# A change to a kernel

A Trainium2 kernel in raw Bass. Each change is traced through the code before it is run; then its result is given, and at the end why.

## The inputs

From the reference program:

~~~python
D_MODEL = 1024
BATCH = 1
SEQ = 1024
DEPTH = 1
DEC_BATCH = 8
DEC_SEQ = 1
PAST_LEN = 512
PAGE_SIZE = 128
HEAD_DIM = 64
DIL_GROUPS = ((128, 1), (512, 4), (2048, 16))
HEADS_PER_GROUP = 4
N_ATTN_HEADS = HEADS_PER_GROUP * len(DIL_GROUPS)
ATTN_W = N_ATTN_HEADS * HEAD_DIM
ATTN_OUT_W = HEADS_PER_GROUP * HEAD_DIM
STRIDE_STEPS = 128
CHUNK = 128
SG_GROUPS = 4
SG_GROUP_W = 128
SG_W = SG_GROUPS * SG_GROUP_W
D_FF = -(-8 * D_MODEL // (3 * 256)) * 256
IN_W = 3 * ATTN_W + 2 * SG_W + 2 * D_MODEL
EPS = 1e-6
SCALE = HEAD_DIM ** -0.5
NEG = -1e30
kernel_name = 'gated_dilated_attn_gmlp_decoder_step'
_drawn_inputs = setup_inputs
def setup_inputs(seed: int = 0) -> dict:
    key = jax.random.key(seed)
    ks = jax.random.split(key, 24)
    f32 = jnp.float32
    def nrm(k, shape, scale):
        return jax.random.normal(k, shape, f32) * scale
    def gain(k, shape):
        return 1.0 + 0.05 * jax.random.normal(k, shape, f32)
    cache_len = [min(w, PAST_LEN) for (w, _) in DIL_GROUPS]
    return {
        'x_prompt': nrm(ks[0], (BATCH, SEQ, D_MODEL), 1.0),
        'x_sample': nrm(ks[1], (DEC_BATCH, DEC_SEQ, D_MODEL), 1.0),
        'cache_win0': nrm(ks[2], (DEPTH, DEC_BATCH, cache_len[0], 2, HEADS_PER_GROUP, HEAD_DIM), 1.0),
        'cache_win1': nrm(ks[3], (DEPTH, DEC_BATCH, cache_len[1], 2, HEADS_PER_GROUP, HEAD_DIM), 1.0),
        'cache_win2': nrm(ks[4], (DEPTH, DEC_BATCH, cache_len[2], 2, HEADS_PER_GROUP, HEAD_DIM), 1.0),
        'g_mix_pre': gain(ks[5], (DEPTH, D_MODEL)),
        'g_mix_post': gain(ks[6], (DEPTH, D_MODEL)),
        'g_ffn_pre': gain(ks[7], (DEPTH, D_MODEL)),
        'g_ffn_post': gain(ks[8], (DEPTH, D_MODEL)),
        'w_in': nrm(ks[9], (DEPTH, D_MODEL, IN_W), D_MODEL ** -0.5),
        'ln_v_g': gain(ks[10], (DEPTH, SG_W)),
        'ln_v_b': nrm(ks[11], (DEPTH, SG_W), 0.02),
        'w_sg': nrm(ks[12], (DEPTH, SG_GROUPS, CHUNK, CHUNK), 0.5 * CHUNK ** -0.5),
        'b_sg': 1.0 + nrm(ks[13], (DEPTH, SG_GROUPS, CHUNK), 0.1),
        'w_proj_attn': nrm(ks[14], (DEPTH, ATTN_OUT_W, D_MODEL), ATTN_OUT_W ** -0.5),
        'w_proj_sg': nrm(ks[15], (DEPTH, SG_W, D_MODEL), SG_W ** -0.5),
        'w_out': nrm(ks[16], (DEPTH, D_MODEL, D_MODEL), D_MODEL ** -0.5),
        'w_gate': nrm(ks[17], (DEPTH, D_MODEL, D_FF), D_MODEL ** -0.5),
        'w_up': nrm(ks[18], (DEPTH, D_MODEL, D_FF), D_MODEL ** -0.5),
        'w_down': nrm(ks[19], (DEPTH, D_FF, D_MODEL), D_FF ** -0.5),
    }
def setup_inputs(seed=0):
    import zlib
    import numpy as np
    out = dict(_drawn_inputs(seed))
    spreads = {}
    factors = {'ln_v_b': 2.759}
    for name, (base, spread) in spreads.items():
        noise = np.random.default_rng([zlib.crc32(name.encode()), seed]).standard_normal(out[name].shape)
        drawn = base * np.exp(spread * noise) if base else spread * noise
        out[name] = __import__('jax').numpy.asarray(drawn.astype(out[name].dtype))
    for name, factor in factors.items():
        out[name] = (out[name] * factor).astype(out[name].dtype)
    return out
~~~

## The kernel

This version passes the check below. Parts that the changes do not touch are left out, as marked.

~~~python
from contextlib import ExitStack
import concourse.bass as bass
from concourse import mybir
ALU = mybir.AluOpType
ACT = mybir.ActivationFunctionType
F32 = mybir.dt.float32
F32R = mybir.dt.float32r
BF16 = mybir.dt.bfloat16
I32 = mybir.dt.int32
P = 128
D = 1024
KD = D // P
SEQ = 1024
NS = 8
NT = SEQ + NS
# ... lines 16 to 40 left out
FG = 4
ROUNDS = KF // FG
RG = (0, 3 * P, 6 * P)
NG = (3 * P, 3 * P, NT - 6 * P)
# ... lines 45 to 59 left out
class Steps:
    def __init__(self, eng, sem):
        self.eng, self.sem, self.n, self.term = eng, sem, 0, 0
    def mark(self, ins):
        ins.then_inc(self.sem, 1)
        self.n += 1
    def link(self, ins):
        ins.then_inc(self.sem, 1)
        self.n += 1
        self.eng.wait_ge(self.sem, self.term + self.n)
# ... lines 70 to 74 left out
def build(nc, A, O):
    ctx = ExitStack()
    sem = lambda name: ctx.enter_context(nc.semaphore(name))
    base = (nc.sbuf_base + 31) // 32 * 32
    RB = KD * NT * 4
    R = [base + RB * i for i in range(5)]
    W = base + 5 * RB
    R4 = base + 4 * RB
    X = R4 + RB
    W = nc.sbuf_usable_end // 32 * 32 - 6 * 4096
    XEND = W
    def at(name, shape, dt, off):
        n = 4 if dt in (F32, F32R, I32) else 2
        for s in shape[1:]:
            n *= s
        assert off + n <= nc.sbuf_usable_end, (name, off, n)
        return nc.alloc_sbuf_tensor_at(name, shape, dt, offset=off), off + (n + 31) // 32 * 32
    with ctx:
        w_raw = [at(f"w_raw{i}", [P, 8 * P], F32, W + 4096 * i)[0] for i in range(2)]
        w_hi = [at(f"w_hi{i}", [P, 8 * P], F32R, W + 4096 * (2 + i))[0] for i in range(2)]
        w_lo = [at(f"w_lo{i}", [P, 8 * P], F32R, W + 4096 * (4 + i))[0] for i in range(2)]
        h_hi, _ = at("h_hi", [P, KD, NT], F32R, R[0])
        h_lo, _ = at("h_lo", [P, KD, NT], F32R, R[1])
        xn, _ = at("xn", [P, 8, D], F32, R[0])
        oa_lo, _o = at("oa_lo", [P, 2, NT], F32R, R[3])
        p67, _o = at("p67", [P, 2, NT], F32, _o)
        f_hi = [at(f"f_hi{g}", [P, KD, NG[g]], F32R, R[1] + 4 * KD * RG[g])[0] for g in range(3)]
        mb, _ = at("mb", [P, KD, NT], F32, R[2])
        m_hi, _ = at("m_hi", [P, KD, NT], F32R, R[2])
        a_hi, _o = at("a_hi", [P, FG, NT], F32R, R[2])
        a_lo, _ = at("a_lo", [P, FG, NT], F32R, _o)
        d_hi = [at(f"d_hi{i}", [P, 8 * P], F32R, R[2] + 2 * NT * 4 + 4096 * i)[0] for i in range(2)]
        d_lo = [at(f"d_lo{i}", [P, 8 * P], F32R, R[2] + (FG + 2) * NT * 4 + 4096 * i)[0] for i in range(2)]
        uv, _ = at("uv", [P, 8, NT], F32, R[3])
        ob_hi, _o = at("ob_hi", [P, 4, NT], F32R, R[3])
        ob_lo, _ = at("ob_lo", [P, 4, NT], F32R, _o)
        m_lo, _ = at("m_lo", [P, KD, NT], F32R, R[4])
        y2, _ = at("y2", [P, KD, NT], F32, R[4])
        g_pre, _o = at("g_pre", [P, D], F32, R[2])
        lnvg, _o = at("lnvg", [P, SGW], F32, _o)
        lnvb, _o = at("lnvb", [P, SGW], F32, _o)
        bsg, _o = at("bsg", [P, 4, P], F32, _o)
        wsg, _o = at("wsg", [P, 4, P], F32, _o)
        wsT, _o = at("wsT", [P, 4, P], F32, _o)
        vc, _o = at("vc", [P, 4, P], F32, _o)
        vt, _o = at("vt", [P, SGW], F32, _o)
        mixt, _o = at("mixt", [P, 4, P], F32, _o)
        w00, _o = at("w00", [NS, 8], F32, _o)
        vw, _o = at("vw", [NS, SGW], F32, _o)
        iot, _o = at("iot", [P, 256], I32, _o)
        iom, _o = at("iom", [P, 256], I32, _o)
        gpack, _o = at("gpack", [KD, P], F32, _o)
        assert _o <= R[3]
        oaT, _o = at("oaT", [P, 2, NT], F32, R[3])
        pr_at = _o
        pr, _o = at("pr", [P, 2, 768], F32, _o)
        prT_at = _o
        prT, _o = at("prT", [P, 2, 6, P], F32, _o)
        ob, _o = at("ob", [P, 2, 8, P], F32, _o)
        gt, _o = at("gt", [P, 2, TG], F32, _o)
        assert _o <= R[4]
        srow, _ = at("srow", [4, SEQ], F32, prT_at)
        wb, _ = at("wb", [P, 2, 8, P], F32, pr_at)
        cv, _o = at("cv", [P, 24, 256], F32, R[3] + 2 * NT * 4)
        assert _o <= R[4]
        qk, _o = at("qk", [P, 6, NT], F32, R4)
        vtok, _o = at("vtok", [P, 24, P], F32, _o)
        kst, _ = at("kst", [P, 13, P], F32, _o)
        vT, _o = at("vT", [P, GROUPS, NT], F32, _o)
        VTO = _o + 256
        ga, _o = at("ga", [P, 6, NT], F32, R4)
        oa_hi, _ = at("oa_hi", [P, 2, NT], F32R, _o)
        qb = [at(f"qb{i}", [P, AW], F32, _o + 4 * AW * i)[0] for i in range(2)]
        kraw, _ = at("kraw", [P, 8, 256], F32, R4 + 4 * NT * 4)
        _o += 4 * AW * 2
        assert _o <= X
        f_lo = [at(f"f_lo{g}", [P, KD, NG[g]], F32R, R[3] + 4 * KD * RG[g])[0] for g in range(3)]
        xin = [at(f"xin{i}", [P, D], F32, R4 + 4096 * i)[0] for i in range(8)]
        xins, _ = at("xins", [P, D], F32, X)
        m_far, _o = at("m_far", [P, 2, 256], BF16, XEND - 3648)
        sqkv, _o = at("sqkv", [P, 2, 9, NS], F32, _o)
        st_at, _o = at("st_at", [P, 2, 8, 4], F32, _o)
        mx, _o = at("mx", [P, 2, 2], F32, _o)
        sn, _o = at("sn", [P, 8, 4], F32, _o)
        wt, _o = at("wt", [P, 4, 8, 2], F32, _o)
        ident, _o = at("ident", [P, P], F32, _o)
        gains, _o = at("gains", [P, KD], F32, _o)
        stat, _o = at("stat", [P, 64], F32, _o)
        assert _o <= XEND and XEND - 3648 >= VTO, (_o, XEND)
        kq, _o = at("kq", [P, 2, 256], F32, X)
        ov, _ = at("ov", [P, 2, 256], F32, X)
        qz, _o = at("qz", [P, 2, 3, NS, 2], F32, _o)
        sst, _o = at("sst", [P, 2, 96], F32, _o)
        ssr, _o = at("ssr", [32, 320], F32, _o)
        spT, _o = at("spT", [P, 6, 32], F32, _o)
        smask, _o = at("smask", [32, 3, NS], F32, _o)
        svt, _o = at("svt", [NS, 3, 2, 256], F32, _o)
        qtok, _o = at("qtok", [NS, GROUPS, 256], F32, _o)
        qb.append(at("qb2", [P, AW], F32, _o)[0])
        assert _o <= XEND - 3648
        xs, _o = at("xs", [P, D], F32, X)
# ... lines 176 to 181 stand in the diff
        t1a, _ = at("t1a", [P, D], F32, last1)
        t1b, _ = at("t1b", [P, D], F32, last1 + 4 * KD * NG[2] - 4096)
        t3a, _ = at("t3a", [P, D], F32, last3)
        t3b, _ = at("t3b", [P, D], F32, last3 + 4096)
        tb = [(tA, tB, t1b), (t3a, t3b, t1a), (tA, tB, t1b)]
        tz = [at(f"tz{i}", [P, D], F32, R[1] + 4096 * i)[0] for i in range(3)]
        two = [nc.alloc_psum_tensor(name, [P, 1024], F32) for name in ("bank", "bankC", "psAB", "psT")]
        half = [[x[:, 512 * i:512 * i + 512] for i in range(2)] for x in two]
        bank, psT = [half[0][0], half[0][1], half[1][0]], half[3]
# ... lines 191 to 194 left out
        psY = [bank, [psA, psB, psC]]
        psZ = [psT, psR]
        psZ = [psZ[t % 2] for t in range(7)] + [bank[0:2], [bank[2], psC]]
        psZ2 = [two[3 - t % 2] for t in range(7)] + two[0:2]
        gbank = bank[0:2]
        psS = [[psA, psB], [psC, bank[2]]]
        q_rows = nc.dram_tensor("q_rows", (NS, AW), F32).ap()
        w_in_s = [sem(f"w_landed{i}") for i in range(2)]
        w_hi_s, w_lo_s = sem("w_hi_done"), sem("w_lo_done")
        full = [sem(f"bank_full{i}") for i in range(3)]
        free = [sem(f"bank_free{i}") for i in range(3)]
        dve_s, act_s, pool_s = sem("dve_step"), sem("act_step"), sem("pool_step")
        x_in = [sem(f"x_landed{i}") for i in range(9)]
        eps_s = sem("eps_written")
        gpre_in, small_in, gains_in = sem("g_pre_landed"), sem("small_landed"), sem("gains_landed")
        ident_s, masks_s, gains_t, gains_s = sem("ident_done"), sem("masks_done"), sem("gains_turned"), sem("gains_done")
        x_sq, x_v, x_sd, x_h, x_t, x_hi, x_lo = [sem("x_" + s) for s in (
            "squared", "var", "sd", "scaled", "turned", "hi", "lo")]
        uv_s = sem("uv_copied")
        tril_s, ws_t, ws_c = sem("w_sg_masked"), sem("w_sg_turned"), sem("w_sg_copied")
        ln_u, ln_v, ln_t, ln_var, ln_sd, ln_n, ln_mix, ln_o, ln_hi, ln_lo, ln_w, ln_wt = [sem("ln_" + s) for s in (
            "gelu_u", "gelu_v", "turned", "var", "sd", "normalised", "mixed", "gated", "hi", "lo", "weighted", "wturned")]
        sgv_out = sem("sg_v_stored")
        kv_t, kv_d = sem("kv_turned"), sem("kv_stored")
        kv_c = [sem("kv_copied_act"), sem("kv_copied_dve")]
        at_s, at_m, at_p, at_t0, at_t1, at_c0, at_c1, at_pv, at_o, at_gu = [sem("at_" + s) for s in (
            "scores", "max", "probs", "turned0", "turned1", "copied0", "copied1", "pv", "out", "gated")]
        mg_t, mg_a, mg_d, mg_p, mg_r, mg_e, mg_w, mg_o, mg_done = [sem("merge_" + s) for s in (
            "near_turned", "copied_act", "copied_dve", "near_in_place", "exponents", "exp", "sum", "sum_turned", "done")]
        q_out = sem("s_query_stored")
        sk_in = [sem(f"k_cache_landed{i}") for i in range(8)]
        sq_in = [sem(f"s_query_landed{i}") for i in range(3)]
        sv_in = sem("v_cache_landed")
        s_ov, s_ot = sem("s_pv_copied"), sem("s_pv_turned")
        s_qz, s_kq, s_sc, s_self, s_sst, s_rows, s_ssr, s_exp, s_pn, s_pt, s_ptc, s_pv, s_oa, s_nt, s_nc, s_out = [
            sem("s_" + s) for s in ("queries", "k_times_q", "scores", "self", "scores_out", "rows", "rows_out",
                                    "exp", "probs", "probs_turned", "probs_out", "pv", "o_out", "new_turned", "new_out",
                                    "new_stored")]
        oa_h, oa_s, m_t, m_h, m_l, ga_s = sem("oa_hi"), sem("oa_lo"), sem("m_sum"), sem("m_hi"), sem("m_lo"), sem("ga_tanh")
        xr_in, row_in = [sem(f"x_again{i}") for i in range(9)], sem("gain_row_landed")
        y_full, y_free = [[sem(f"y1_{name}{h}") for h in range(2)] for name in ("full", "free")]
        wo_unit, y_sq, y_v, y_sd = sem("w_out_unit_used"), sem("y1_squared"), sem("y1_var"), sem("y1_sd")
# ... lines 237 to 242 stand in the diff
        block = ctx.enter_context(nc.Block())
        tgc = [slice(TG * t, TG * t + TG) for t in range(3)]
        tgf = [slice(RG[g], RG[g] + NG[g]) for g in range(3)]
        tok = [slice(P * t, P * t + rows_of(t)) for t in range(9)]
        TILES_OF = (3, 6, 9)
        def chunks(w, r0, kc, c0, width):
            return w[r0:r0 + kc * P, bass.ds(c0, width)].rearrange("(k p) c -> p k c", p=P)
# ... lines 250 to 255 left out
        def _(sp):
            w_in = A["w_in"][0]
            def load_w(u, par, src, kc):
                if not isinstance(u, int) or u >= 2:
                    sp.wait_ge(w_lo_s, u - 1)
                sp.dma_start(w_raw[par][:].rearrange("p (k c) -> p k c", k=kc), src).then_inc(w_in_s[par], 16)
            xp = A["x_prompt"][0].rearrange("(t p) d -> t p d", p=P)
            x_s = A["x_sample"].rearrange("b s d -> (b s) d")
            for t in range(8):
                sp.dma_start(xin[t][:], xp[t]).then_inc(x_in[t], 16)
                if t == 0:
                    sp.dma_start(g_pre[:], A["g_mix_pre"][0:1, :].broadcast_to([P, D])).then_inc(gpre_in, 16)
# ... lines 268 to 288 left out
            def store_kv(pair):
                sp.wait_ge(kv_c[0], 5 * (pair + 1))
                sp.wait_ge(kv_c[1], 5 * (pair + 1))
                for g, name in enumerate(("kv_prompt_g0", "kv_prompt_g1", "kv_prompt_g2")):
                    for kv in range(2):
                        dst = O[name][0, 0, :, kv, 2 * pair:2 * pair + 2, :].rearrange("s h d -> s (h d)")
                        src = vtok if kv else kst
                        if g == 0:
                            sp.dma_start(dst, src[:, 7 if kv else 12, :]).then_inc(kv_d, 16)
                            continue
# ... lines 299 to 336 left out
            sp.dma_start(grow[:], A["g_mix_post"][0:1, :].broadcast_to([P, D])).then_inc(row_in, 16)
# ... lines 338 to 357 left out
            sp.dma_start(grow[:], A["g_ffn_post"][0:1, :].broadcast_to([P, D])).then_inc(row_in, 16)
# ... lines 359 to 380 left out
        def _(pe):
            mm = nc.tensor.matmul
# ... lines 383 to 389 left out
            def job(m, par, b, tg, kc, width, hi, lo, out=None, wait=True, aside=None):
                if wait:
                    pe.wait_ge(free[tg], m + 1)
                for k in range(kc):
                    if aside and k in aside:
                        aside[k]()
                    ws = slice(width * k + P * b, width * k + P * b + P)
# ... lines 397 to 409 left out
            def first_job(n):
# ... lines 411 to 416 left out
                job(j, j, 0, tg, 8, P, h_hi, h_lo, bank[n % 3], wait=False)
# ... lines 418 to 430 left out
            turn(psC[:, 0:KD], gpack[:, :]).then_inc(gains_t, 1)
# ... lines 432 to 652 left out
            def sample_pv():
                pe.wait_ge(s_ptc, 3)
                pe.wait_ge(sv_in, 16 * 24)
                for q, ps in ((0, psB), (1, psC)):
                    for g in range(GROUPS - 1):
                        for c in range(4):
                            mm(ps[32 * c:32 * c + 32, 0:256], spT[:, g, :], cv[:, 3 * (4 * q + c) + g, :],
                               start=(g == 0), stop=False)
                for q, ps in ((0, psB), (1, psC)):
                    for c in range(4):
                        mm(ps[32 * c:32 * c + 32, 0:256], spT[0:32, 2, :], cv[0:32, 3 * (4 * q + c) + 2, :],
                           start=False, stop=True)
                for g in range(GROUPS):
                    ins = mm(psA[0:32, 256:512], spT[0:NS, 3 + g, :], svt[:, g, 1, :], start=(g == 0), stop=(g == 2))
# ... lines 667 to 691 left out
            def f_turn(g, k):
                if k == 0:
                    pe.wait_ge(f_tok, 3 * g + 3)
                if 8 * g + k >= 2:
                    pe.wait_ge(f_l, 8 * g + k - 1)
                for i in range(3):
                    rows = rows_of(3 * g + i)
                    ins = turn(psT[k % 2][:, P * i:P * i + rows], tb[g][i][0:rows, P * k:P * k + P])
                ins.then_inc(f_t, 1)
# ... lines 701 to 706 stand in the diff
                    mm(out, m_lo[:, k, tok[t]], w_hi[par][:, ws], start=False, stop=False)
                    ins = mm(out, m_hi[:, k, tok[t]], w_lo[par][:, ws], start=False, stop=(k == KD - 1))
                return ins
            for g in range(3):
                for n in range(8):
                    h, q = n // 4, n % 4
                    u = U0["wo"] + 8 * g + n
                    pe.wait_ge(w_lo_s, u + 1)
                    if g == 0 and h == 0:
                        pe.wait_ge(m_l, 6 * q + 6)
                    for i in range(3):
                        if q == 0 and g:
                            pe.wait_ge(y_free[h], 3 * g - 2 + i)
# ... lines 720 to 728 left out
            def f_job(out, par, tg, aside={}):
                for k in range(KD):
                    if k in aside:
                        f_turn(2, aside[k])
                    ws = slice(P * k, P * k + P)
                    for w, x in ((w_hi, f_hi), (w_hi, f_lo), (w_lo, f_hi)):
                        ins = mm(out[:, 0:NG[tg]], w[par][:, ws], x[tg][:, k, :], start=(k == 0 and w is w_hi and x is f_hi),
                                 stop=(k == KD - 1 and w is w_lo))
                ins.then_inc(full[tg], 1)
            def d_job(out, hi, lo, tg, kc, at):
                for k in range(kc):
                    ws = at(k)
                    mm(out[:, 0:NG[tg]], hi[:, ws], a_hi[:, k, tgf[tg]], start=(k == 0), stop=False)
                    mm(out[:, 0:NG[tg]], hi[:, ws], a_lo[:, k, tgf[tg]], start=False, stop=False)
                    ins = mm(out[:, 0:NG[tg]], lo[:, ws], a_hi[:, k, tgf[tg]], start=False, stop=(k == kc - 1))
# ... lines 744 to 748 left out
            for s in range(2 * len(HEAD)):
# ... lines 750 to 753 left out
                if s < 3:
                    pe.wait_ge(y_free[0], 7 + s)
                else:
                    wait_head(s - 3)
                f_job(bank[s % 3], u % 2, tg, ASIDE.get(s, {}))
            def gate_up(i, js):
                for j in js:
                    for e in range(2):
                        pe.wait_ge(w_lo_s, UF + 12 * i + 2 * j + e + 1)
                        for tg in range(3):
# ... lines 764 to 766 left out
                            f_job(bank[tg], e, tg)
# ... lines 768 to 791 left out
            for n, (kind, tg, b) in enumerate(TAIL):
# ... lines 793 to 813 left out
                else:
                    par = "gu".index(kind)
                    pe.wait_ge(w_lo_s, U0["tail"] + 3 + par)
# ... lines 817 to 822 left out
        def _(act):
            fn = nc.scalar.activation
            def split(u, par, m_used):
                act.wait_ge(w_in_s[par], 16 * (u // 2 + 1) if isinstance(u, int) else u)
                if m_used is not None:
                    act.wait_ge(full[2], m_used)
                fn(w_hi[par][:], w_raw[par][:], ACT.Copy).then_inc(w_hi_s, 1)
            def split_in(u0, per, i, j, m_used):
                u = u0 + j + 2
                par = u % 2
# ... lines 833 to 837 left out
                act.wait_ge(w_in_s[par], 16 * (u // 2 + 1) + 8 * per * i)
                act.wait_ge(full[2], m_used)
                fn(w_hi[par][:], w_raw[par][:], ACT.Copy).then_inc(w_hi_s, 1)
            def square(t):
# ... lines 842 to 845 left out
                fn(uv[0:rows, 2 + t % 6, 0:D], src[0:rows, :], ACT.Square, accum_out=stat[0:rows, t:t + 1]).then_inc(x_sq, 1)
            def x_high(t):
                n = P if t < 8 else NS
                act.wait_ge(x_t, t + 1)
                for a in range(2):
                    fn(h_hi[:, 4 * a:4 * a + 4, P * t:P * t + n], by4(psX[t % 2][a][:, :], n), ACT.Copy).then_inc(x_hi, 1)
            def first_copies(tg, js=(0, 1)):
                for j in js:
                    act.wait_ge(full[tg], j + 1)
                    fn(uv[:, j, tgc[tg]], bank[(2 * tg + j) % 3][:, 0:TG], ACT.Copy).then_inc(free[tg], 1)
            def rms(t):
                rows = P if t < 8 else NS
                act.wait_ge(x_v, t + 1)
                fn(stat[0:rows, 18 + t:19 + t], stat[0:rows, 9 + t:10 + t], ACT.Sqrt).then_inc(x_sd, 1)
# ... lines 860 to 898 left out
            fn(gains[:], psC[:, 0:KD], ACT.Copy).then_inc(gains_s, 1)
            act.wait_ge(ws_t, 1)
            fn(wsT[:, :, :].rearrange("p g t -> p (g t)"), psT[0][:, :], ACT.Copy).then_inc(ws_c, 1)
            with act.Fori(1, 4) as i:
                for j in range(2):
                    for tg in range(3):
                        act.wait_ge(full[tg], 2 * i + j + 1)
                        fn(uv[:, 2 * i + j, tgc[tg]], bank[tg][:, 0:TG], ACT.Copy).then_inc(free[tg], 1)
# ... lines 907 to 924 left out
            def kv_copy(pair):
                for a in range(0, 10, 2):
                    act.wait_ge(kv_t, 10 * pair + a + 1)
                    out = vtok[:, 4 * a:4 * a + 4] if a < 6 else kst[:, 4 * (a - 6):4 * (a - 6) + 4]
                    fn(out, by4(psK[a % 4][:, :]), ACT.Copy).then_inc(kv_c[0], 1)
# ... lines 930 to 939 left out
            for j in range(9):
# ... lines 941 to 944 left out
                fn(stat[0:rows, 40:41], stat[0:rows, 39:40], ACT.Sqrt).then_inc(ln_sd, 1)
# ... lines 946 to 950 left out
                fn(ob_hi[:, :, P * j:P * j + n], mixt[:, :, 0:n], ACT.Copy).then_inc(ln_hi, 1)
# ... lines 952 to 954 left out
            with act.Fori(0, 2) as i:
                for j in range(2):
                    for b in range(2):
                        for tg in range(3):
                            m = 4 * i + 2 * j + b
                            act.wait_ge(full[tg], M0["pb"] + m + 1)
                            fn(mb[:, m, tgc[tg]], bank[tg][:, 0:TG], ACT.Copy, scale=0.5).then_inc(free[tg], 1)
                    split_in(U0["pb"], 2, i, j, M0["pb"] + 4 * i + 2 * j + 2)
            def attention(pair, U, M):
                def probs(T, e):
# ... lines 965 to 967 left out
                    for kind, cols in enumerate((slice(256 - n0, 256), slice(256, 256 + 2 * w))):
                        ins = fn(pr[:, e, cols], pr[:, e, cols], ACT.Exp, scale=SCALE, bias=st_at[:, kind, T, e:e + 1],
                                 accum_out=st_at[:, kind, T, 2 + e:3 + e])
                    ins.then_inc(at_p, 1)
                def copy0(T, e):
# ... lines 973 to 977 left out
                    fn(prT[:, e, 0:half, :], by4(psT[0][:, :])[:, 0:half], ACT.Copy).then_inc(at_c0, 1)
                def copy1(T, e):
# ... lines 980 to 982 left out
                    fn(prT[:, e, half:nb, :], by4(psT[1][:, :])[:, 0:nb - half], ACT.Copy).then_inc(at_c1, 1)
# ... lines 984 to 1006 left out
            def merge_copy(pair):
                act.wait_ge(mg_t, 2 * pair + 1)
                fn(srow[:, 0:512], psA[0:4, :], ACT.Copy).then_inc(mg_a, 1)
# ... lines 1010 to 1027 left out
            def oa_high(tg):
                act.wait_ge(mg_done, 4)
                act.wait_ge(s_kq, 24)
                fn(oa_hi[:, :, tgc[tg]], oaT[:, :, tgc[tg]], ACT.Copy).then_inc(oa_h, 1)
            act.wait_ge(kv_d, 16 * 52)
            for j in range(6):
                for tg in range(3):
# ... lines 1035 to 1037 left out
                    fn(ga[:, j, tgc[tg]], bank[tg][:, 0:TG], ACT.Tanh, scale=0.5).then_inc(free[tg], 1)
                    if (j, tg) == (3, 2):
                        act.wait_ge(s_ssr, 1)
                        fn(ssr[:, 0:312], ssr[:, 0:312], ACT.Exp, scale=SCALE, bias=stat[0:32, 53:54],
                           accum_out=stat[0:32, 54:55]).then_inc(s_exp, 1)
# ... lines 1043 to 1052 left out
            def m_high(k):
                act.wait_ge(m_t, k + 1)
                fn(m_hi[:, k // 3, tgc[k % 3]], m_part(k), ACT.Copy).then_inc(m_h, 1)
            def pa_copy(k):
                act.wait_ge(full[k % 3], M0["pa"] + k // 3 + 1)
                fn(m_part(k), bank[k % 3][:, 0:TG], ACT.Copy).then_inc(free[k % 3], 1)
# ... lines 1059 to 1069 left out
            for k in range(18, 24):
# ... lines 1071 to 1074 left out
                fn(gt[:, k % 2, :], bank[tg][:, 0:TG], ACT.Tanh, scale=0.5).then_inc(free[tg], 1)
# ... lines 1076 to 1079 left out
                g, h, q = (w - 2) // 8, (w - 2) % 8 // 4, (w - 2) % 4
                if q == 3:
                    act.wait_ge(y_full[h], 3 * g + 3)
                else:
                    act.wait_ge(wo_unit, 6 * g + 3 * h + q + 1)
                split(U0["wo"] + w, w % 2, None)
            def y_first(g, i):
                t, rows, T = 3 * g + i, rows_of(3 * g + i), tb[g][i]
# ... lines 1088 to 1099 stand in the diff
                act.wait_ge(y_v, g + 1)
                fn(stat[:, 9:12], stat[:, 6:9], ACT.Sqrt, scale=1.0 / D, bias=stat[:, 62:63]).then_inc(y_sd, 1)
            def x1_square(g, i):
                t, rows = 3 * g + i, rows_of(3 * g + i)
                act.wait_ge(x1_s, t + 1)
                fn(tb[g][i][0:rows, :], x_rows(t), ACT.Square, accum_out=stat[0:rows, 15 + i:16 + i]).then_inc(x1_q, 1)
                act.wait_ge(x1_q, t + 1)
                fn(stat[0:rows, 18 + i:19 + i], stat[0:rows, 15 + i:16 + i], ACT.Sqrt, scale=1.0 / D, bias=stat[0:rows, 62:63]
                   ).then_inc(x1_sd, 1)
            def f_scale(g, i):
                t, rows = 3 * g + i, rows_of(3 * g + i)
                act.wait_ge(x1_r, t + 1)
                fn(tb[g][i][0:rows, :], x_rows(t), ACT.Copy, scale=stat[0:rows, 21 + i:22 + i]).then_inc(f_tok, 1)
            def f_high(g, k):
                act.wait_ge(f_t, 8 * g + k + 1)
                fn(f_hi[g][:, k, :], psT[k % 2][:, 0:NG[g]], ACT.Copy, scale=gains[:, k:k + 1]).then_inc(f_h, 1)
            def silu(m, tg, src, n):
# ... lines 1117 to 1119 left out
                fn(sg[:, tgf[tg]], src[:, 0:NG[tg]], ACT.Silu).then_inc(free[tg], 1)
            def a_high(m, j, tg):
                act.wait_ge(free[tg], m + 2)
                fn(a_hi[:, j, tgf[tg]], sg[:, tgf[tg]], ACT.Copy).then_inc(ff_h, 1)
            for g in range(3):
# ... lines 1125 to 1146 left out
                for k in range(KD):
# ... lines 1148 to 1151 left out
            def head_silu(s):
                j, tg, u, n = head_at(s)
                silu(M0["ffn"] + n, tg, bank[s % 3], None if n < 2 else
# ... lines 1155 to 1195 left out
            def split_ff(i, j, m):
# ... lines 1197 to 1199 left out
                fn(w_hi[j % 2][:], w_raw[j % 2][:], ACT.Copy).then_inc(w_hi_s, 1)
# ... lines 1201 to 1221 left out
            def split_down(j):
                act.wait_ge(w_in_s[j], 16 * ((U0["tail"] + 4) // 2 + 1))
                fn(d_hi[j][:], w_raw[j][:], ACT.Copy).then_inc(w_hi_s, 1)
            def at_bank(job):
                return bank[TAIL.index(job) % 3]
            def z_square(t):
# ... lines 1228 to 1230 left out
                fn(y2[0:rows, :, to:to + P], psZ2[t][0:rows, :].rearrange("p (k n) -> p k n", k=KD), ACT.Square,
                   accum_out=stat[0:rows, c:c + 1]).then_inc(z_sq, 1)
# ... lines 1233 to 1255 left out
        def _(dve):
# ... lines 1257 to 1261 left out
            v.memset(stat[:, 62:63], EPS).then_inc(eps_s, 1)
            def lo_split(u, par):
                dve.wait_ge(w_hi_s, u + 1)
                v.tensor_tensor(w_lo[par][:], w_raw[par][:], w_hi[par][:].bitcast(F32), ALU.subtract).then_inc(w_lo_s, 1)
            def lo_in(u0, per, i, j):
                par = (u0 + j) % 2
# ... lines 1268 to 1284 left out
            def scaled(t):
# ... lines 1286 to 1290 left out
                v.scalar_tensor_tensor(src[0:rows, :], src[0:rows, :], stat[0:rows, 27 + t:28 + t], g_pre[0:rows, :],
                                       ALU.mult, ALU.mult).then_inc(x_h, 1)
# ... lines 1293 to 1323 left out
            v.tensor_scalar(m_far[:, 1, :], iom[:], 0.0, NEG, ALU.is_gt, ALU.mult).then_inc(far_s, 1)
# ... lines 1325 to 1336 left out
            for c in range(9):
# ... lines 1338 to 1341 left out
                v.tensor_scalar(stat[0:n, 39:40], stat[0:n, 37:38], EPS, None, ALU.add).then_inc(ln_var, 1)
# ... lines 1343 to 1348 left out
                v.tensor_tensor(vt[0:n, :], vt[0:n, :], lnvb[0:n, :], ALU.add).then_inc(ln_n, 1)
# ... lines 1350 to 1358 left out
                if c < 8:
                    st.link(v.tensor_tensor(mixt[:], by4(psA[:, :]), bsg[:], ALU.add))
                    v.tensor_tensor(mixt[:], mixt[:], uv[:, 0:4, cols], ALU.mult).then_inc(ln_o, 1)
                else:
                    v.tensor_tensor(mixt[:, :, 0:n], by4(psA[:, :], n), uv[:, 0:4, cols], ALU.mult).then_inc(ln_o, 1)
# ... lines 1364 to 1373 left out
            def attention(pair, U, M):
                def maxima(T, e):
# ... lines 1376 to 1387 left out
                    v.tensor_scalar(st_at[:, :, T, e], mx[:, e, :], -SCALE, None, ALU.mult).then_inc(at_m, 1)
                def gated(q):
                    part = mb[:, 4 * pair + q // 3, tgc[q % 3]]
                    dve.wait_ge(free[q % 3], M + q // 3 + 2)
                    v.scalar_tensor_tensor(part, gt[:, q % 2, :], 1.0, part, ALU.add, ALU.mult).then_inc(at_gu, 1)
# ... lines 1393 to 1416 left out
            def merge_copy(pair):
                dve.wait_ge(mg_t, 2 * pair + 2)
                v.tensor_copy(srow[:, 512:SEQ], psB[0:4, :]).then_inc(mg_d, 1)
# ... lines 1420 to 1436 left out
            def merge_sum(pair):
# ... lines 1438 to 1440 left out
                for a in range(2):
                    dve.wait_ge(mg_o, 4 * pair + a + 1)
                    part = apart[:, 2 * a:2 * a + 2]
                    st.mark(v.tensor_tensor(part, part, psT[a][:, :].rearrange("p (r h i) -> p r h i", r=2, h=2), ALU.mult))
                for a in range(2):
                    dve.wait_ge(mg_o, 4 * pair + a + 3)
                    part = ob[:, 1, 4 * a:4 * a + 4, :].rearrange("p t i -> p (t i)")
# ... lines 1448 to 1451 left out
                for h in range(2):
                    half = slice(512 * h, 512 * h + 512)
                    v.tensor_tensor(oaT[:, pair, half].rearrange("p (i r) -> p i r", r=4),
                                    near[:, half].rearrange("p (i r) -> p i r", r=4),
                                    far[:, :, h, :].rearrange("p r i -> p i r"), ALU.add).then_inc(mg_done, 1)
# ... lines 1457 to 1485 left out
            def k_scores(kk):
# ... lines 1487 to 1492 left out
                v.tensor_tensor(kq[0:ck, kk % 2, :], kraw[0:ck, kk % 8, :], qb[n % 3][0:ck, 256 * g:256 * g + 256], ALU.mult).then_inc(s_kq, 1)
# ... lines 1494 to 1499 left out
            for j in range(6):
# ... lines 1501 to 1506 left out
                if j == 3:
# ... lines 1508 to 1514 left out
                    v.tensor_scalar(stat[0:32, 53:54], stat[0:32, 55:56], -SCALE, None, ALU.mult).then_inc(s_ssr, 1)
                    dve.wait_ge(s_exp, 1)
                    st.link(v.reciprocal(stat[0:32, 56:57], stat[0:32, 54:55]))
                    v.tensor_scalar(ssr[:, 0:312], ssr[:, 0:312], stat[0:32, 56:57], None, ALU.mult).then_inc(s_pn, 1)
# ... lines 1519 to 1528 left out
                if j == 5:
# ... lines 1530 to 1532 left out
                    st.link(v.tensor_copy(sst[:, 0, 0:64], psT[1][:, 0:64]))
                    for p in range(2):
                        for q in range(2):
                            for e in range(2):
                                hd, at_n = slice(HD * e, HD * e + HD), SEQ + 4 * q
                                first = P * (2 * q + p) + 16 * q + 2 * p + e
                                own = 32 * p + 16 * q + 2 * p + e
                                v.tensor_tensor(oaT[hd, p, at_n:at_n + 4], psT[0][hd, first:first + 109:36],
                                                sst[hd, 0, own:own + 13:4], ALU.add).then_inc(s_oa, 1)
# ... lines 1542 to 1546 left out
            def merge_product(k):
                if k < 18:
                    dve.wait_ge(full[k % 3], M0["pa"] + k // 3 + 1)
                    v.scalar_tensor_tensor(m_part(k), m_part(k), 1.0, bank[k % 3][:, 0:TG], ALU.add, ALU.mult
                                           ).then_inc(free[k % 3], 1)
                else:
                    dve.wait_ge(free[k % 3], M0["gc"] + k // 3 - 6 + 2)
                    v.scalar_tensor_tensor(m_part(k), gt[:, k % 2, :], 1.0, m_part(k), ALU.add, ALU.mult).then_inc(ga_s, 1)
            def merge_total(k):
# ... lines 1556 to 1559 left out
                v.scalar_tensor_tensor(m_part(k), m_part(k), 0.5, mb[:, k // 3, tgc[k % 3]], ALU.mult, ALU.add).then_inc(m_t, 1)
# ... lines 1561 to 1578 left out
            def y_var(g):
                dve.wait_ge(y_sq, 3 * g + 3)
                v.tensor_tensor(stat[:, 6:9], stat[:, 0:3], stat[:, 3:6], ALU.add).then_inc(y_v, 1)
            def y_factor(g):
                dve.wait_ge(y_sd, g + 1)
                st.link(v.reciprocal(stat[:, 12:15], stat[:, 9:12]))
            def x1_term(g, i):
                t, rows, T = 3 * g + i, rows_of(3 * g + i), tb[g][i]
                if t == 0:
# ... lines 1588 to 1595 stand in the diff
                dve.wait_ge(y_free[1], t + 1)
                v.tensor_tensor(x_rows(t), x_rows(t), T[0:rows, :], ALU.add).then_inc(x1_s, 1)
            def x1_factor(g, i):
                t, rows = 3 * g + i, rows_of(3 * g + i)
                dve.wait_ge(x1_sd, t + 1)
                v.reciprocal(stat[0:rows, 21 + i:22 + i], stat[0:rows, 18 + i:19 + i]).then_inc(x1_r, 1)
            def f_low(g, k):
                dve.wait_ge(f_h, 8 * g + k + 1)
                v.scalar_tensor_tensor(f_lo[g][:, k, :], psT[k % 2][:, 0:NG[g]], gains[:, k:k + 1],
                                       f_hi[g][:, k, :].bitcast(F32), ALU.mult, ALU.subtract).then_inc(f_l, 1)
            def product(m, tg, src):
                dve.wait_ge(full[tg], m + 1)
                dve.wait_ge(free[tg], m + 1)
                v.tensor_tensor(sg[:, tgf[tg]], src[:, 0:NG[tg]], sg[:, tgf[tg]], ALU.mult).then_inc(free[tg], 1)
            def y2_add(m, c, tg, src, first=False):
                dve.wait_ge(full[tg], m + 1)
                part = y2[:, c, tgf[tg]]
                if first:
                    v.tensor_copy(part, src[:, 0:NG[tg]]).then_inc(free[tg], 1)
                else:
                    v.tensor_tensor(part, part, src[:, 0:NG[tg]], ALU.add).then_inc(free[tg], 1)
            for g in range(3):
# ... lines 1618 to 1623 stand in the diff
                lo_out(8 * g + 2)
                if g:
                    x1_term(g - 1, 1)
                    x1_factor(g - 1, 0)
                    x1_add(g - 1, 1)
                lo_out(8 * g + 3)
                if g:
                    x1_term(g - 1, 2)
                    x1_factor(g - 1, 1)
                    x1_add(g - 1, 2)
                lo_out(8 * g + 4)
                if g:
# ... lines 1636 to 1641 stand in the diff
                    if g:
                        f_low(g - 1, k)
# ... lines 1644 to 1649 stand in the diff
            x1_term(2, 0)
            x1_add(2, 0)
            x1_term(2, 1)
            x1_add(2, 1)
            x1_factor(2, 0)
            x1_term(2, 2)
            x1_add(2, 2)
# ... lines 1657 to 1674 left out
            def ffn_round(i, first):
                for j in range(first, FG):
                    lo_split(UF + 12 * i + 2 * j + 2, 0)
                    for tg in range(3):
                        product(M0["ffn"] + 16 * i + 2 * j + 1, tg, bank[tg])
                    lo_split(UF + 12 * i + 2 * j + 3, 1)
                for j in range(4):
                    for b in range(2):
                        for tg in range(3):
                            y2_add(M0["ffn"] + 16 * i + 8 + 2 * j + b, 2 * j + b, tg, bank[tg],
# ... lines 1685 to 1691 left out
            for tg in range(3):
                product(M + 1, tg, bank[tg])
# ... lines 1694 to 1697 left out
            def at_bank(job):
                return bank[TAIL.index(job) % 3]
# ... lines 1700 to 1702 left out
            def z_half(t, a):
                rows, c, n = rows_of(t), 42 + t, Z_ORDER.index(t)
                T = [tA, tB][t % 2] if t < 6 else tz[t - 6]
                if a == 0:
                    dve.wait_ge(z_sd, n + 1)
                    st.link(v.reciprocal(stat[0:rows, c:c + 1], stat[0:rows, c - 9:c - 8]))
# ... lines 1709 to 1712 left out
                ins = v.scalar_tensor_tensor(T[0:rows, 512 * a:512 * a + 512], psZ[t][a][0:rows, :], stat[0:rows, c:c + 1],
                                             grow[0:rows, 512 * a:512 * a + 512], ALU.mult, ALU.mult)
# ... lines 1715 to 1721 left out
            def z_sum(t):
                dve.wait_ge(z_e, Z_ORDER.index(t) + 1)
                v.tensor_tensor(x_rows(t), x_rows(t), tz[t - 6][0:rows_of(t), :], ALU.add).then_inc(z_s[0], 1)
# ... lines 1725 to 1757 left out
        def _(pool):
            g_ = nc.gpsimd
            st = Steps(pool, pool_s)
            st.link(g_.memset(ident[:], 0.0))
            g_.affine_select(out=ident[:], in_=ident[:], compare_op=ALU.not_equal, fill=1.0, base=0, pattern=[[-1, P]],
                             channel_multiplier=1).then_inc(ident_s, 1)
            pool.wait_ge(small_in, 96)
            for g in range(4):
                g_.affine_select(out=wsg[:, g, :], in_=wsg[:, g, :], compare_op=ALU.is_ge, fill=0.0, base=0,
                                 pattern=[[-1, P]], channel_multiplier=1).then_inc(tril_s, 1)
            def keep(t, base_, pattern, mult):
                return g_.affine_select(out=t, in_=t, compare_op=ALU.is_ge, fill=NEG, base=base_, pattern=pattern,
                                        channel_multiplier=mult)
            g_.iota(iot[:], pattern=[[-1, 256]], base=P, channel_multiplier=1).then_inc(iota_s, 1)
            st.link(g_.memset(m_far[:, 0, :], 0.0))
            st.link(keep(m_far[:, 0, :], P, [[-1, 256]], 1))
            st.link(keep(m_far[:, 0, :], 0, [[1, 256]], -1))
# ... lines 1775 to 1778 left out
            st.link(g_.memset(smask[:], 0.0))
            st.link(g_.affine_select(out=smask[:], in_=smask[:], compare_op=ALU.is_ge, fill=NEG, base=0,
                                     pattern=[[0, 3], [-4, NS]], channel_multiplier=1))
            g_.affine_select(out=smask[:], in_=smask[:], compare_op=ALU.is_ge, fill=NEG, base=3,
# ... lines 1783 to 1805 left out
                load_query(n)
            load_keys(range(23, 24))
            pool.wait_ge(mg_done, 4)
            pool.wait_ge(at_gu, 26)
            load_values(range(24))
            def m_part(k):
                return (ga[:, k // 3] if k < 18 else p67[:, k // 3 - 6])[:, tgc[k % 3]]
            for k in range(24):
# ... lines 1814 to 1819 stand in the diff
                                 ALU.subtract).then_inc(ff_l, 1)
            for n, (j, tg, u) in enumerate(HEAD):
                a_low(j, tg, n)
            for j in range(2, FG):
                for tg in range(3):
                    a_low(j, tg, 3 * j + tg)
            for i in range(1, ROUNDS):
                for j in range(FG):
# ... lines 1828 to 1831 left out
            def z_add(t):
                pool.wait_ge(z_e, Z_ORDER.index(t) + 1)
                T = [tA, tB][t % 2] if t < 6 else tz[t - 6]
                g_.tensor_tensor(x_rows(t), x_rows(t), T[0:rows_of(t), :], ALU.add).then_inc(z_s[1], 1)
# ... lines 1836 to 1844 left out
_OUTS = [("y_prompt", (1, SEQ, D)), ("y_sample", (NS, 1, D)),
# ... lines 1846 to 1849 left out
def kernel(**inputs):
# ... lines 1851 to 1863 left out
    return tuple(r.results[0][f"out_{name}"] for name, _ in _OUTS)
~~~

## The check

Each version is built for the chip and then run in the instruction-level simulator with its race detector on. The run must end, and the outputs must be finite and agree with the reference within bounds. A version can fail by a data race, a semaphore race, a deadlock, NaN or inf, wrong values, a read of memory that it has not written, or a refusal by the build. The simulator fills memory that was never written with NaN and refuses most reads of bytes that still belong to an earlier tile. The race detector takes semaphore waits and drains, with what follows from them, as order. Queue order serves between TensorE's matmuls and transposes, except in the row-tile case below; on another engine it does not order a compute instruction's write after an earlier compute instruction's read, whatever the distance. It also counts as data races, when nothing orders them, two engines on one PSUM bank and 32-partition quadrant, reads included; two matmuls from different row tiles of one tiling mode into one bank and quadrant; and two Pool instructions in which different Q7 cores both read or both write the same 16 partitions, the cores being counted from each operand's start partition. A wait on an engine's compute instruction covers its earlier compute instructions. Most reads of SBUF or PSUM bytes last written under another tensor's name are refused, padding included.

## Change 1, to the kernel above

~~~diff
--- before.py
+++ after.py
@@ -176,6 +176,7 @@
         grow, _o = at("grow", [P, D], F32, _o)
         tA, _o = at("tA", [P, D], F32, _o)
         tB, _o = at("tB", [P, D], F32, _o)
+        m_dec, _ = at("m_dec", [P, KD, 40], F32R, _o)
         sg, _o = at("sg", [P, NT], F32, _o)
         assert _o <= XEND - 3648 + 1024, (_o, XEND)
         last1, last3 = R[1] + 4 * KD * RG[2], R[3] + 4 * KD * RG[2]
@@ -237,6 +238,7 @@
         x1_s, x1_q, x1_sd, x1_r = sem("x1_done"), sem("x1_squared"), sem("x1_sd"), sem("x1_factor")
         f_tok, f_t, f_h, f_l = sem("f_scaled"), sem("f_turned"), sem("f_hi"), sem("f_lo")
         iota_s, far_s = sem("iota_done"), sem("m_far_started")
+        md_s, y8_low, y8_sum = sem("m_dec_done"), sem("y1_dec_low_copied"), sem("y1_dec_summed")
         ff_h, ff_l = sem("ff_hi"), sem("ff_lo")
         z_turn, z_sq, z_sd, z_e, z_out = [sem("z_" + s) for s in ("turned", "squared", "sd", "scaled", "stored")]
         z_s = [sem("z_done_dve"), sem("z_done_pool")]
@@ -701,6 +703,15 @@
             def wo_tile(g, h, q, i, par):
                 t = 3 * g + i
                 out = psY[h][i][0:rows_of(t), :]
+                if t == 8:
+                    if (h, q) == (0, 0):
+                        pe.wait_ge(md_s, 1)
+                    both = psY[h][i][0:40, :]
+                    k, ws = 2 * q, [slice(512 * b, 512 * b + 512) for b in range(2)]
+                    mm(both, m_dec[:, k, :], w_hi[par][:, ws[0]], start=(k == 0), stop=False)
+                    mm(out, m_hi[:, k, tok[t]], w_lo[par][:, ws[0]], start=False, stop=False)
+                    mm(out, m_hi[:, k + 1, tok[t]], w_lo[par][:, ws[1]], start=False, stop=False)
+                    return mm(both, m_dec[:, k + 1, :], w_hi[par][:, ws[1]], start=False, stop=(k + 2 == KD))
                 for b in range(2):
                     k, ws = 2 * q + b, slice(512 * b, 512 * b + 512)
                     mm(out, m_hi[:, k, tok[t]], w_hi[par][:, ws], start=(k == 0), stop=False)
@@ -1088,12 +1099,21 @@
                 act.wait_ge(y_full[0], t + 1)
                 if t == 0:
                     act.wait_ge(s_out, 48)
+                if t == 8:
+                    fn(T[0:NS, 0:512], bank[i][32:40, :], ACT.Copy).then_inc(y8_low, 1)
+                    return
                 fn(T[0:rows, 512:D], bank[i][0:rows, :], ACT.Square, accum_out=stat[0:rows, i:i + 1])
                 fn(T[0:rows, 0:512], bank[i][0:rows, :], ACT.Copy).then_inc(y_free[0], 1)
             def y_second(g):
                 for i in range(3):
                     t, rows, T = 3 * g + i, rows_of(3 * g + i), tb[g][i]
                     act.wait_ge(y_full[1], t + 1)
+                    if t == 8:
+                        fn(T[0:NS, 512:D], psY[1][i][32:40, :], ACT.Copy).then_inc(y8_low, 1)
+                        act.wait_ge(y_free[0], 9)
+                        act.wait_ge(y8_sum, 1)
+                        fn(sg[0:NS, 0:D], T[0:NS, :], ACT.Square, accum_out=stat[0:NS, i:i + 1]).then_inc(y_sq, 1)
+                        continue
                     act.wait_ge(y_free[0], t + 1)
                     fn(T[0:rows, 512:D], psY[1][i][0:rows, :], ACT.Square, accum_out=stat[0:rows, 3 + i:4 + i]).then_inc(y_sq, 1)
             def y_root(g):
@@ -1588,8 +1608,13 @@
                     dve.wait_ge(row_in, 16)
                 r = stat[0:rows, 12 + i:13 + i]
                 st.mark(v.scalar_tensor_tensor(T[0:rows, 0:512], T[0:rows, 0:512], r, grow[0:rows, 0:512], ALU.mult, ALU.mult))
-                v.scalar_tensor_tensor(T[0:rows, 512:D], psY[1][i][0:rows, :], r, grow[0:rows, 512:D], ALU.mult, ALU.mult
+                second = psY[1][i][0:rows, :] if t < 8 else T[0:rows, 512:D]
+                v.scalar_tensor_tensor(T[0:rows, 512:D], second, r, grow[0:rows, 512:D], ALU.mult, ALU.mult
                                        ).then_inc(y_free[1], 1)
+            def dec_sum(h):
+                part = tb[2][2][0:NS, 512 * h:512 * h + 512]
+                dve.wait_ge(y8_low, h + 1)
+                v.tensor_tensor(part, part, psY[h][2][0:NS, :], ALU.add).then_inc(y8_sum if h else y_free[0], 1)
             def x1_add(g, i):
                 t, rows, T = 3 * g + i, rows_of(3 * g + i), tb[g][i]
                 dve.wait_ge(xr_in[t], 16)
@@ -1618,6 +1643,9 @@
                 if g:
                     y_var(g - 1)
                     lo_out(8 * g + 1)
+                    if g == 2:
+                        dve.wait_ge(y_v, 2)
+                        st.link(v.memset(stat[0:NS, 5:6], 0.0))
                     y_factor(g - 1)
                     x1_term(g - 1, 0)
                     x1_add(g - 1, 0)
@@ -1636,6 +1664,8 @@
                     x1_factor(g - 1, 2)
                 lo_out(8 * g + 5)
                 lo_out(8 * g + 6)
+                if g == 2:
+                    dec_sum(0)
                 for k in range(KD):
                     if k in (3, 6):
                         lo_out(8 * g + 6 + k // 3)
@@ -1644,6 +1674,7 @@
             def head_product(s):
                 j, tg, u, n = head_at(s)
                 product(M0["ffn"] + n, tg, bank[s % 3])
+            dec_sum(1)
             y_var(2)
             lo_out(25)
             y_factor(2)
@@ -1814,6 +1845,10 @@
                 pool.wait_ge(m_h, k + 1)
                 g_.tensor_tensor(m_lo[:, k // 3, tgc[k % 3]], m_part(k), m_hi[:, k // 3, tgc[k % 3]].bitcast(F32),
                                  ALU.subtract).then_inc(m_l, 1)
+            pool.wait_ge(m_l, 24)
+            for r in range(4):
+                g_.tensor_copy(m_dec[:, :, NS * r:NS * r + NS], m_hi[:, :, SEQ:NT])
+            g_.tensor_copy(m_dec[:, :, 32:40], m_lo[:, :, SEQ:NT]).then_inc(md_s, 1)
             def a_low(j, tg, g3):
                 pool.wait_ge(ff_h, g3 + 1)
                 g_.tensor_tensor(a_lo[:, j, tgf[tg]], sg[:, tgf[tg]], a_hi[:, j, tgf[tg]].bitcast(F32),
~~~

### Trace

1. Hunks in order.
- Layout: `m_dec` [P, 8, 40] F32R is placed at the offset of `sg`; `sg` does not move.
- Semaphores: `md_s`, `y8_low`, `y8_sum` are new.
- PE `wo_tile`, t = 8: two 40-row matmuls with `m_dec` and two 8-row matmuls with `w_lo`, into bank[2] (h = 0) and psC (h = 1).
- ACT `y_first` and `y_second`, t = 8: copies of rows 32:40 into `t1b`, then one Square over 1024 columns into `sg`, with its sum in stat column 2.
- DVE: `x1_term` takes its second half from T for t = 8; `dec_sum(0)` and `dec_sum(1)` are added; stat[0:8, 5] is zeroed.
- Pool: five copies build `m_dec` after `m_l` 24.

2. Space. AW is 768, from 12 heads of 64. Above X come xs 4096, grow 4096, tA 4096 and tB 4096, so `m_dec` starts at X+16384 and takes 8·40·4 = 1280 bytes, to X+17664. `sg` takes 4128, to X+20512, as before. The assertion on `sg` sees the same `_o`, so no new space is used.

3. Who held those bytes earlier? Adding kq 2048, qz 384, sst 768, ssr 1280, spT 768, smask 96, svt 6144 and qtok 3072 gives 14560. Thus `qb2` is X+14560 to X+17632 and overlaps. `vT` ends at R4+49440 = X+16416 and overlaps by 32 bytes. `m_far` lies higher when XEND is near its asserted minimum: the `sg` assertion puts its start at X+19488 or above, clear of `m_dec`.
Can Pool's write meet a late read of `qb2`? Pool waits for `m_h` up to 24. ACT's `oa_high` comes before the merge of m and has `act.wait_ge(s_kq, 24)`, which covers all 24 `k_scores`. The `vT` uses precede `mg_done` 4, also waited there. Both overlaps are ordered.

4. Building `m_dec`. In the k loop Pool waits `m_h` k+1, last 24, so every `m_high` is complete. It then waits `m_l` 24, its own count, so `m_lo` is complete too. Source columns 1024:1032 lie in tgc[2] = 688:1032. The copies write columns 0:8, 8:16, 16:24, 24:32 and 32:40, which is every column of all 8 k. All operands are in SBUF and start at partition 0, so each Q7 core stays on its own partitions. The first four copies carry no increment, but the fifth increments `md_s`, and a wait on it covers earlier Pool instructions. The outputs are F32R, like Pool's earlier `m_lo` writes, and the values are already rounded.

5. The PE arithmetic. For q = 0, k = 0: the 40-row matmul starts, giving rows 0:32 = m_hi·w_hi (four times the eight tokens) and rows 32:40 = m_lo·w_hi. Then m_hi·w_lo for k = 0 and k = 1 is added to rows 0:8, and the k = 1 40-row matmul adds to both. For q = 3, k = 6, the last has stop, since 6+2 = 8. Does the partial output disturb the written bits? The Trainium skill's PSUM page says a starting matmul clears the bank over the quadrants it writes and later ones add where bits are set. The start covers quadrants 0 and 1; the 8-row matmuls touch only quadrant 0, already set. Rows 0:8 plus rows 32:40 equal the three old products. Contraction is 128 partitions in all, so no row tiles differ.

6. Freeing before the start. For g = 2, i = 2, q = 0 the PE waits `y_free[h]` ≥ 6. For h = 0 that is ACT's read of tile 5; for h = 1 it is DVE's `x1_term(1, 2)`, itself behind `y_sq` 6 and thus ACT's psC read. Rows 8:40 were part of those full reads.

7. First half. ACT waits `y_full[0]` 9, copies bank[2][32:40] to T[0:8, 0:512] and increments `y8_low` to 1. `dec_sum(0)` waits 1, adds bank[2][0:8] and increments `y_free[0]`.
Can two engines' increments on `y_free[0]` meet one wait? ACT gives 1 to 8; its copy for t = 8 follows tile 7's in queue, and `y8_low` ≥ 1 covers the earlier one. So DVE's increment is always the ninth. PE waits 7, 8, 9 for s = 0, 1, 2; bank[2] is taken at s = 2, after both readers. The count is unambiguous.

8. Second half. ACT waits `y_full[1]` 9, copies psC[32:40] to T[0:8, 512:1024], and `y8_low` becomes 2. `dec_sum(1)` waits 2, adds psC[0:8] and gives `y8_sum` 1. ACT then waits `y_free[0]` 9 and `y8_sum` 1 and squares T[0:8, :]. Each DVE instruction has one PSUM input, and ACT reads from partition 32 alone. PE has finished with psC, so no bank conflict is seen.

9. Is the Square's output on `sg` safe? It overwrites `m_dec` in partitions 0:8. The last PE read of `m_dec` belongs to h = 1, q = 3, and `y_full[1]` 9 covers it. Later `silu` writes of `sg` on ACT come behind `y_v` 3, which follows `y_sq` 9, so they are ordered. `silu` writes `sg` by tgf before `product` reads it, so no read crosses the names.

10. Statistics. `y_var(2)` adds stat 0:3 and 3:6. Column 2 rows 0:8 holds the full sum, so column 5 must be 0. The memset comes after `y_var(1)`, with `dve.wait_ge(y_v, 2)` completing that read, and `st.link` completes it before use. No g = 2 ACT write goes to column 5. The Square's sum in column 2 follows `y8_sum`, hence follows `y_var(1)`. Rows 8 and up hold stale finite values that tile 8 does not use.

11. `x1_term(2, 2)`: T[0:8, 512:D] is read and written in place. DVE's own write by `dec_sum(1)` is complete, since `y_sq` 9 follows ACT's wait on `y8_sum`. ACT's reading Square is behind the same `y_sq` 9. `y_free[1]` still reaches 9.

12. Deadlock. `dec_sum(0)` stands after `lo_out(22)` and before `f_low(1, 0)`. `split` for w = 21 waits `y_full[0]` ≥ 9 and w = 22 waits `wo_unit` 16, so the PE has passed h = 0 by then. A cycle needs ACT to issue `y_first(2, 2)` behind a `f_high(1, k)` with k ≥ 2. Those ACT lines (1125 to 1151) are left out; nothing printed shows such an order, and the split waits place h = 0's end before the k loop. `dec_sum(1)` stands directly before `y_var(2)`, which already needed ACT's `y_second(2)`. `md_s` depends only on Pool work that the PE's `m_l` 24 wait already needed.

13. Weighing. No fault is found. The riskiest access is the reuse of `sg`'s bytes for `m_dec` and then for the Square, closed by `act.wait_ge(y_full[1], t + 1)`, with the earlier `qb2` closed by `act.wait_ge(s_kq, 24)`. The remaining doubt is the unseen ACT order around `y_first(2, 2)`. The forecast is that the version passes.

Verdict before the run: it passes the check (chance of passing: 84 in 100).

### Result

The version passed the check. It also gave the right result on a Trainium2 chip.

## Why change 1 passed

A near version failed with a data race:

~~~text
RaceCondition: Single-core race (core 0)
WRITE(stat_127) without proper synchronization with prior op READ(stat_127) which is DVE instruction #654, but this WRITE is only synchronized with DVE instructions through #650.
Prior Instruction I-13801 : DVE TensorTensor wait:S[y1_squared]>=6 out=[dt.float32@stat_127_set+6:[[64, 128], [1, 3]]] in=[dt.float32@stat_127_set:[[64, 128], [1, 3]], dt.float32@stat_127_set+3:[[64, 128], [1, 3]]] op=AluOpType.add  update:S[y1_var]++1
Current Instruction I-13802 : DVE Memset out=[dt.float32@stat_127_set+5:[[64, 8], [1, 1]]] mode=Const constant=0  update:S[dve_step]++1
~~~

From that version to this one:

~~~diff
--- before.py
+++ after.py
@@ -1643,7 +1643,8 @@
                 if g:
                     y_var(g - 1)
+                    lo_out(8 * g + 1)
                     if g == 2:
+                        dve.wait_ge(y_v, 2)
                         st.link(v.memset(stat[0:NS, 5:6], 0.0))
-                    lo_out(8 * g + 1)
                     y_factor(g - 1)
                     x1_term(g - 1, 0)
~~~

For tile 8 one Square now sums all 1024 columns into stat column 2, so column 5 must be zero in rows 0:8 when `y_var(2)` adds `stat[:, 3:6]`. The weak place is the added DVE memset of `stat[0:NS, 5:6]`. Earlier on the same engine, with `lo_out(17)` between them, `y_var(1)` reads that column. `dve.wait_ge(y_v, 2)` keeps it right: `y_v` is incremented only by `y_var`, so 2 means `y_var(1)` has completed. `st.link` then completes the memset before DVE goes on.

The near version put the memset directly after `y_var(1)`, without that wait. The message names the pair: DVE #654, the add waiting `S[y1_squared]>=6` and reading `stat_127_set+3` with count 3, and I-13802, the memset of `stat_127_set+5`, synchronised only through #650. The check's stated rule is that queue order on DVE does not order a write after an earlier read, whatever the distance. Putting the instructions of `lo_out(8 * g + 1)` between the two therefore gives no order by distance; whether a wait inside it would give one cannot be read here, since its body is left out. The added wait gives the order whatever that body holds. The passing kernel had no such write on DVE: ACT wrote column 5 in `y_second`, behind semaphores.

The near version was not run on a chip, as far as is shown. This version was right in both.

The trace in hindsight. Step 10 decided it: it named the memset, the earlier read by `y_var(1)` and `dve.wait_ge(y_v, 2)` as the closing line. Step 13 ranked the `sg` bytes as riskiest, whereas the near run broke at stat column 5. The recounts hold: 14560, X+17632, 49440 and X+16416, X+17664, X+19488, and `wo_unit` 12+3+0+1 = 16. Step 12 rested on left-out ACT lines and on the body of `lo_out`. Step 9's place for `silu` after `y_v` 3, and step 3's claim that the `vT` uses end before `mg_done` 4, also rest on unprinted lines. The pass settles these doubts for the simulator; the chip's right result is separate evidence.

To carry over. When a DVE write is added to a column that an earlier DVE instruction reads, look between them for a wait on that reader's own increment, on a later DVE compute instruction's, or on one that another engine gives behind its own wait for either of these, or for a drain. Under this checker, neither queue order nor instructions placed between them count.
